# A change to a kernel

A Trainium2 kernel in Tile for eight cores. Each change is traced through the code before it is run; then its result is given, and at the end why.

## The inputs

From the reference program:

~~~python
D_MODEL = 1024
BATCH = 1
SEQ = 512
DEPTH = 2
HEAD_DIM = 64
MIX_WIDTH = D_MODEL
FOURIER_WIDTH = MIX_WIDTH // 2
N_HEADS = (MIX_WIDTH - FOURIER_WIDTH) // HEAD_DIM
N_KV_HEADS = 2
KV_GROUP = N_HEADS // N_KV_HEADS
WINDOW = 128
BLOCK = 128
ROPE_THETA = 10000.0
D_FF = 2816
CONV_WIDTH = 3
EPS = 1e-6
Q_COLS = N_HEADS * HEAD_DIM
KV_COLS = N_KV_HEADS * HEAD_DIM
IN_COLS = FOURIER_WIDTH + Q_COLS + 2 * KV_COLS
kernel_name = "hybrid_fourier_swa_convffn_encoder"
_drawn_inputs = setup_float32
def setup_float32(seed: int = 0) -> dict:
    key = jax.random.key(0)
    ks = jax.random.split(key, 16)
    f32 = jnp.float32
    res_scale = (2.0 * DEPTH) ** -0.5
    def nrm(k, shape, scale):
        return jax.random.normal(k, shape, f32) * scale
    return {
        "x": nrm(ks[0], (BATCH, SEQ, D_MODEL), 1.0),
        "norm1": 1.0 + nrm(ks[1], (DEPTH, D_MODEL), 0.02),
        "w_in": nrm(ks[2], (DEPTH, D_MODEL, IN_COLS), D_MODEL ** -0.5),
        "w_fourier": nrm(ks[3], (DEPTH, FOURIER_WIDTH, FOURIER_WIDTH), FOURIER_WIDTH ** -0.5),
        "b_fourier": nrm(ks[4], (DEPTH, FOURIER_WIDTH), 0.02),
        "q_norm": 1.0 + nrm(ks[5], (DEPTH, HEAD_DIM), 0.02),
        "k_norm": 1.0 + nrm(ks[6], (DEPTH, HEAD_DIM), 0.02),
        "sink": nrm(ks[7], (DEPTH, N_HEADS), 0.5),
        "g_fourier_out": 1.0 + nrm(ks[8], (DEPTH, FOURIER_WIDTH), 0.02),
        "g_attn_out": 1.0 + nrm(ks[9], (DEPTH, Q_COLS), 0.02),
        "w_o": nrm(ks[10], (DEPTH, MIX_WIDTH, D_MODEL), MIX_WIDTH ** -0.5 * res_scale),
        "norm2": 1.0 + nrm(ks[11], (DEPTH, D_MODEL), 0.02),
        "w_up": nrm(ks[12], (DEPTH, D_MODEL, 2 * D_FF), D_MODEL ** -0.5),
        "conv_w": nrm(ks[13], (DEPTH, CONV_WIDTH, 2 * D_FF), CONV_WIDTH ** -0.5),
        "conv_b": nrm(ks[14], (DEPTH, 2 * D_FF), 0.02),
        "w_down": nrm(ks[15], (DEPTH, D_FF, D_MODEL), D_FF ** -0.5 * res_scale),
    }
def setup_float32(seed=0):
    import zlib
    import numpy as np
    out = dict(_drawn_inputs(seed))
    spreads = {}
    factors = {'norm1': 3.169,
     'b_fourier': 3.3,
     'q_norm': 6.724,
     'k_norm': 7.362,
     'sink': 8.0,
     'g_fourier_out': 6.714,
     'g_attn_out': 5.834,
     'norm2': 5.515,
     'conv_b': 5.217}
    for name, (base, spread) in spreads.items():
        noise = np.random.default_rng([zlib.crc32(name.encode()), seed]).standard_normal(out[name].shape)
        drawn = base * np.exp(spread * noise) if base else spread * noise
        out[name] = __import__('jax').numpy.asarray(drawn.astype(out[name].dtype))
    for name, factor in factors.items():
        out[name] = (out[name] * factor).astype(out[name].dtype)
    return out
def setup_inputs():
    return {k: jnp.asarray(v).astype(jnp.bfloat16) for k, v in setup_float32(0).items()}
~~~

## The kernel

This version passes the check below. Parts that the changes do not touch are left out, as marked.

~~~python
import numpy as np
import ml_dtypes
import concourse.bass as bass
from concourse import mybir
BF = mybir.dt.bfloat16
HF = mybir.dt.float16
F32 = mybir.dt.float32
I32 = mybir.dt.int32
ACTF = mybir.ActivationFunctionType
ALU = mybir.AluOpType
ALL = ("core_a", "core_b", "hbm")
GROUPS = [list(range(8))]
# ... lines 13 to 17 left out
def _consts():
# ... lines 19 to 21 left out
    gtok = np.array([[[_tok(r, 4 * p + g) for g in range(4)] for p in range(16)] for r in range(8)]).reshape(128, 4)
    idx = np.arange(n)
    ang = 2.0 * np.pi * ((idx[:, None] * idx[None, :]) % n) / n
    C = np.cos(ang) / np.sqrt(n)
    S = np.sin(ang) / np.sqrt(n)
    dft = np.stack([C, -S], 0).reshape(2, 4, 128, n).transpose(2, 0, 1, 3)
    seq = np.zeros((8, 128, 4, 2, 64), np.float32)
    for r in range(8):
        seq[r, :, :, 0, :] = C[gtok][:, :, own[r]]
        seq[r, :, :, 1, :] = S[gtok][:, :, own[r]]
    d = 64
    inv = 1.0 / (10000.0 ** (np.arange(0, d, 2, dtype=np.float32) / d))
    a = own[:, None, :].astype(np.float32) * inv[None, :, None]
    cos = np.cos(a)
    sin = np.sin(a)
    cos64 = np.concatenate([cos, cos], 1)
    sin64 = np.concatenate([-sin, sin], 1)
    rope = np.stack([np.concatenate([cos64, cos64], 1), np.concatenate([sin64, sin64], 1)], 2)
    natural = own.reshape(-1)
    maskT = np.where(np.abs(own[:, :, None] - natural[None, None, :]) <= 128, 0.0, NEG)
    perm = np.zeros((128, 128))
    for i in range(128):
        j = i + 32 if (i % 64) < 32 else i - 32
        perm[j, i] = 1.0
    blk = np.zeros((128, 128))
    blk[:64, :64] = 1.0 / 64
    blk[64:, 64:] = 1.0 / 64
    eye = np.eye(128)
    dup = np.zeros((128, 128))
    swp = np.zeros((128, 128))
    for i in range(128):
        dup[i % 64, i] = 1.0
        swp[(i % 64 + 32) % 64, i] = 1.0
    mats = np.stack([eye, perm, blk, dup, swp], 1)
    selw = np.zeros((128, 136), np.float32)
    bck = np.zeros((8, 4, 128), np.float32)
    for hh in range(2):
        selw[64 * hh:64 * hh + 64, 8 + hh] = 1.0 / 64
        for j in range(4):
            bck[2 * j + hh, j, 64 * hh:64 * hh + 64] = 1.0
    return {
        "dft": dft.reshape(128, -1).astype(bf),
        "seq": seq.reshape(8 * 128, 512).astype(bf),
        "rope": rope.reshape(8 * 128, 128).astype(np.float32),
        "maskT": maskT.reshape(8 * 64, 512).astype(np.float16),
        "mats": mats.reshape(128, -1).astype(bf),
        "selw": selw.astype(np.float16),
        "bck": bck.reshape(8, -1).astype(np.float16),
    }
def kernel(tc, ins, outs):
    nc = tc.nc
    K = {k: nc.inline_tensor(v, name="cst_" + k) for k, v in _consts().items()}
    out = outs[0]
    pid = nc.sync.partition_id()
    from contextlib import ExitStack
    with ExitStack() as st:
        cp = st.enter_context(tc.sbuf_pool(name="const", bufs=1))
        wp = st.enter_context(tc.sbuf_pool(name="wts", bufs=1))
        ap = st.enter_context(tc.sbuf_pool(name="act", bufs=1))
        tp = st.enter_context(tc.sbuf_pool(name="tmp", bufs=1))
        tq = st.enter_context(tc.sbuf_pool(name="tmp2", bufs=2))
        pools = {t: st.enter_context(tc.psum_pool(name="ps" + t, bufs=n)) for t, n in (("a", 2), ("t", 4), ("b", 1), ("s", 1))}
        def ct(shape, dt, name):
            return cp.tile(shape, dt, name=name)
        dma = nc.sync.dma_start
        mats = ct([128, 5, 128], BF, "mats")
        nc.scalar.dma_start(out=mats[:].rearrange("p a b -> p (a b)"), in_=K["mats"][:, :])
        eye, perm, blk64, dupm, swpm = [mats[:, i, :] for i in range(5)]
        cmat = ct([128, 4, 128], BF, "cmat")
        one1k, one512, one1, epsm = [cmat[:, i, :] for i in range(4)]
        hi = float(ml_dtypes.bfloat16(1e-6))
        for ap_, v in ((one1k, 1.0 / 1024), (epsm, 0.0), (epsm[0:1], hi), (epsm[32:33], 1e-6 - hi),
                       (one512, 1.0 / 512), (one1, 1.0)):
            nc.vector.memset(ap_, v)
        prow1 = ct([16, 128], BF, "prow1")
        nc.scalar.dma_start(out=prow1[:], in_=ins["norm1"][:, :].rearrange("l (k p) -> (l k) p", p=128))
        xr = ct([64, 1024], BF, "xr")
# ... lines 99 to 104 stand in the diff
        for l in range(2):
            W[l]["up"] = wp.tile([128, 8, 2, 352], BF, name=f"wup{l}")
            W[l]["dn"] = wp.tile([128, 3, 1024], BF, name=f"wdn{l}")
        def load_in(l, parts):
            wi = ins["w_in"][l].rearrange("(k p) c -> p k c", p=128)
            res = []
            for nm in parts:
                lo, n = {"kv": (1024, 256), "u": (0, 512), "q": (512, 512)}[nm]
                W[l][nm] = wp.tile([128, 8, n], BF, name="w" + nm)
                for c in range(0, n, 256 if nm == "u" else n):
                    d = 256 if nm == "u" else n
                    res.append(dma(out=W[l][nm][:, :, c:c + d], in_=wi[:, :, lo + c:lo + c + d]))
            return res
        bfp = [ct([128, 512], BF, f"bfp{l}") for l in range(2)]
        for l in range(2):
            nc.gpsimd.memset(bfp[l][:], 0.0)
        def load_f(l):
            W[l]["f"] = wp.tile([128, 4, 512], BF, name="wf")
            return [dma(out=W[l]["f"][:], in_=ins["w_fourier"][l].rearrange("(k p) c -> p k c", p=128)),
                    dma(out=bfp[l][0:1, :], in_=ins["b_fourier"][l:l + 1, :])]
        def load_o(l):
            W[l]["of"] = wp.tile([128, 4, 1024], BF, name="wof")
            W[l]["oa"] = wp.tile([128, 4, 1024], BF, name="woa")
            return [dma(out=W[l]["of"][:], in_=ins["w_o"][l, 0:512, :].rearrange("(k p) c -> p k c", p=128))] + [
                dma(out=W[l]["oa"][64 * hh:64 * hh + 64],
                    in_=ins["w_o"][l, 512 + 256 * hh:768 + 256 * hh, :].rearrange("(i d) c -> d i c", d=64))
                for hh in range(2)]
        def load_up(l, gvs=(0, 1)):
            wu_ = ins["w_up"][l].rearrange("(k p) f -> p k f", p=128)
            return [dma(out=W[l]["up"][:, :, gv, :], in_=wu_[:, :, bass.ds(pid * 352 + 2816 * gv, 352)]) for gv in gvs]
        def load_dn(l):
            wd_ = ins["w_down"][l]
            return [dma(out=W[l]["dn"][:, 0:2, :], in_=wd_[0:256, :].rearrange("(j p) c -> p j c", p=128)),
                    dma(out=W[l]["dn"][0:96, 2, :], in_=wd_[256:352, :])]
        load_in(0, ["kv"])
        prowq = ct([4, 64], BF, "prowq")
        dma(out=prowq[0:2, :], in_=ins["q_norm"][:, :])
# ... lines 142 to 148 stand in the diff
        nc.gpsimd.memset(bck[:], 0.0)
        dma(out=bck[0:8].rearrange("p a b -> p (a b)"), in_=K["bck"][:, :])
        seq = ct([128, 4, 128], BF, "seq")
        dma(out=seq[:].rearrange("p a b -> p (a b)"), in_=K["seq"][bass.ds(pid * 128, 128), :])
        kkt = ct([128, 2, 2, 512], HF, "kkt")
        kk = [[kkt[:, l, hh, :] for hh in range(2)] for l in range(2)]
        qq = ct([128, 2, 4, 64], HF, "qq")
        def load_mask(l):
            return [dma(out=kkt[o, l, hh, :], in_=K["maskT"][bass.ds(pid * 64, 64), :])
                    for hh, o in ((0, slice(64, 128)), (1, slice(0, 64)))]
        load_mask(0)
# ... lines 160 to 179 stand in the diff
        selb_eye = ct([128, 128], HF, "eyh")
        nc.gpsimd.tensor_copy(selb_eye[:], eye)
        for hh, o in ((0, slice(64, 128)), (1, slice(0, 64))):
            nc.gpsimd.tensor_scalar(qq[o, hh], eye[o, o].unsqueeze(1).to_broadcast([64, 4, 64]), -NEG, None, ALU.mult)
        def psum(shape, dt=F32, tag="a"):
            return pools[tag].tile(shape, dt, name="p" + tag, tag=tag)
        def warm(n, tag="t"):
            pw = psum([128, 512], F32, tag)
            for _ in range(n):
                nc.tensor.matmul(pw[:], eye, mats[:, 0:4, :], start=True, stop=True)
        def gate(d):
            tc.add_manual_dep(d.ins, cc.last_trigger.ins.name,
                              mybir.DependencyInfo(mybir.DependencyClass.Sync, mybir.DependencyReason.DATA),
                              reason="bulk load after the send")
        st.enter_context(tc.manual_schedule(engines={mybir.EngineType.PE, mybir.EngineType.Activation}))
        nc.scalar.activation(dum[:, 2:3], ones64[:, 0:1], ACTF.Sqrt)
        xT = ap.tile([128, 8, 64], F32, name="xT0")
        pn_ = psum([128, 16], BF, "s")
        nc.tensor.transpose(pn_[:], prow1[:], eye[0:16, 0:16])
        par1 = ct([128, 16], F32, "par1")
        nc.scalar.copy(par1[:], pn_[:])
        for e in range(2):
            pt = psum([128, 4, 64], BF)
            for k in range(4):
                nc.tensor.transpose(pt[:, k, :], xr[:, 512 * e + 128 * k:512 * e + 128 * k + 128], eye[0:64, 0:64])
            nc.vector.tensor_copy(xT[:, 4 * e:4 * e + 4], pt[:])
        sinkf = ct([128, 8], F32, "sinkf")
        nsink = ct([128, 8], F32, "nsink")
        par = ct([128, 128], F32, "par")
        cpar = ct([128, 6, 8], F32, "cpar")
        ctab = ct([128, 2, 2, 2, 64], F32, "ctab")
        def params_qk():
# ... lines 212 to 225 stand in the diff
                                                0.125 if qi == 0 else 1.0, ALU.mult, ALU.mult)
        def params_rest():
# ... lines 228 to 238 stand in the diff
                for j in range(3):
                    sz = 128 if j < 2 else 96
                    nc.tensor.transpose(pc_[0:sz, 3 * gv + j, :], crow[:, gv, 128 * j:128 * j + sz], eye[0:8, 0:8])
            cv_, pv_ = [t_[:].rearrange("p (g j) c -> p g j c", g=2) for t_ in (cpar, pc_)]
            nc.scalar.copy(cv_[:, :, 0:2], pv_[:, :, 0:2])
            nc.scalar.copy(cv_[0:96, :, 2], pv_[0:96, :, 2])
        def newton(pss, out_dt, name):
            v = tp.tile([128, 64], F32, name="nv_" + name)
            y = tp.tile([128, 64], F32, name="ny_" + name)
            z = tp.tile([128, 64], out_dt, name="nz_" + name)
            t = tp.tile([128, 64], F32, name="nt_" + name)
            V = nc.vector
            V.tensor_scalar(y[:].bitcast(I32), pss.bitcast(I32), -0.5, 1597463007.0, ALU.mult, ALU.add)
            for it in range(2):
                V.tensor_tensor(t[:], y[:], y[:], ALU.mult)
                V.scalar_tensor_tensor(t[:], t[:], -0.5, pss, ALU.mult, ALU.mult)
                V.scalar_tensor_tensor((z if it else y)[:], t[:], 1.5, y[:], ALU.add, ALU.mult)
            return z
        def root(pss, out_dt, name):
            rt = tp.tile([128, 64], F32, name="rt_" + name)
            nc.scalar.activation(rt[:], pss, ACTF.Sqrt)
            z = tp.tile([128, 64], out_dt, name="rz_" + name)
# ... lines 261 to 277 stand in the diff
            if after:
                after()
            h = ap.tile([128, nk, 64], HF, name=hname)
            hk = nk // 2
            for e in range(2):
                sl = slice(hk * e, hk * e + hk)
                nc.vector.tensor_tensor(h[:, sl], xg[:, sl], rs[:].unsqueeze(1).to_broadcast([128, hk, 64]), ALU.mult)
                if each:
                    each(e, h[:, sl])
            return h
        def dummy(f, col):
            nc.scalar.activation(dum[:, col:col + 1], ones64[:, 0:1], f)
        uvs = [ap.tile([64, 642], BF, name=f"uvs{l}") for l in range(2)]
        uvg = [ap.tile([128, 4, 642], BF, name=f"uvg{l}") for l in range(2)]
        ks = [ap.tile([128, 64], HF, name=f"ks{l}") for l in range(2)]
        hg = [ap.tile([128, 2, 8, 4, 64], HF, name=f"hg{l}") for l in range(2)]
        dp = [ap.tile([128, 8, 4, 64], BF, name=f"dp{e}") for e in range(2)]
        dg = [ap.tile([128, 2, 8, 256], BF, name=f"dg{l}") for l in range(2)]
        og = [dg[0][0:64].rearrange("p e r c -> p (e r c)"), hg[0][0:64].rearrange("p e r k c -> p (e r k c)").bitcast(BF)]
        og = [o.rearrange("p (r c) -> p r c", r=8) for o in og]
        shared = [t for l in range(2) for t in (uvg[l][:], kk[l][0][0:64], kk[l][1][64:128], hg[l][:], dg[l][:])]
        cc = st.enter_context(tc.collective(replica_groups=GROUPS, shared_outs=shared, sems=20))
        semi = iter(cc.sems)
        def bcast(dst, src, **kw):
            s = next(semi)
            inc = cc.remote_dma_broadcast_einops(dst, src, remote_sem=s, **kw)
            cc.wait_inc(s, inc, acquire=[dst])
        for l in range(2):
# ... lines 306 to 312 stand in the diff
                nc.scalar.activation(sq[:], psx[:], ACTF.Square)
                nc.scalar.copy(kb[:], psx[:])
                t1 = tp.tile([128, n, 64], F32, name=f"t1_{n}")
                t2 = tp.tile([128, n, 64], F32, name=f"t2_{n}")
                cb = [ctab[:, l, qi, cs, :].unsqueeze(1).to_broadcast([128, n, 64]) for cs in range(2)]
                nc.vector.tensor_tensor(t1[:], kb[:], cb[0], ALU.mult)
                def sums():
                    pss = psum([128, 64], F32, "s")
                    nc.tensor.matmul(pss[:], epsm, ones64[:], start=True, stop=False)
                    for i in range(n):
                        nc.tensor.matmul(pss[:], sumw(i), sq[:, i, :], start=False, stop=(i == n - 1))
                    prot = psum([128, n, 64], F32, "t")
                    nc.tensor.matmul(prot[:].rearrange("p a b -> p (a b)"), perm, kb[:].rearrange("p a b -> p (a b)"),
                                     start=True, stop=True)
                    nc.vector.tensor_tensor(t2[:], prot[:], cb[1], ALU.mult)
                    nc.vector.tensor_tensor(t1[:], t1[:], t2[:], ALU.add)
                    return pss
                return t1, sums
# ... lines 331 to 347 stand in the diff
            if l == 0:
                for d in load_rest():
                    gate(d)
            else:
                for d in load_o(1) + load_up(1, (1,)) + load_dn(1):
                    gate(d)
            for e in range(2):
                psu = psum([64, 256], F32, "t")
                for k in range(8):
# ... lines 357 to 394 stand in the diff
                pS = psum([128, 512])
# ... lines 396 to 409 stand in the diff
                for hh in range(2):
                    nc.tensor.matmul(t_[:, 256 * hh:256 * hh + 256],
                                     kk[l][hh].rearrange("p (q g) -> p g q", g=4)[:, g],
                                     qq[:, hh].rearrange("p a b -> p (a b)"), start=(hh == 0), stop=False)
                pT.append(t_)
            scores(0)
            scores(1)
            scoresT(0)
            scoresT(1)
            scores(2)
            neg_max(0)
            scoresT(2)
# ... lines 422 to 427 stand in the diff
                    for cs in range(2):
                        nc.tensor.matmul(psf[:, m, :], dft[m // 2][:, cs, c, 128 * (m % 2):128 * (m % 2) + 128],
# ... lines 430 to 453 stand in the diff
                for hh in range(2):
                    for p in range(2):
                        nc.tensor.matmul(pY[:, p, hh, :], PT[g][:, 256 * hh + 128 * p:256 * hh + 128 * p + 128],
                                         uvg[l][:, g, 512 + 65 * hh:577 + 65 * hh],
                                         start=(g == 0 and hh == 0 and p == 0),
                                         stop=(g == 3 and hh == 1 and p == 1))
            den = tp.tile([128, 2, 2], F32, name="den")
            nc.vector.tensor_tensor(den[:], pY[:, :, :, 64], es[:].rearrange("q (hh p) -> q p hh", p=2), ALU.add)
            nc.vector.reciprocal(den[:], den[:])
            yq = tp.tile([128, 2, 2, 64], HF, name="yq")
            nc.vector.tensor_tensor(yq[:], pY[:, :, :, 0:64], den[:].unsqueeze(3).to_broadcast([128, 2, 2, 64]), ALU.mult)
            yas = []
            for c in range(2):
                ya = psum([128, 4, 64], HF, "t")
                for p in range(2):
                    nc.tensor.transpose(ya[:, 2 * p:2 * p + 2, :].rearrange("p a b -> p (a b)"),
                                        yq[:, p].rearrange("q h d -> q (h d)"), selb_eye[:])
                yas.append(ya)
            yan = ap.tile([128, 4, 64], HF, name="yan")
            nc.vector.tensor_tensor(yan[:], yas[0][:], par[:, 40 + 4 * l:44 + 4 * l].unsqueeze(2).to_broadcast([128, 4, 64]),
                                    ALU.mult)
            sqa = tp.tile([128, 4, 64], BF, name="sq4")
            nc.scalar.activation(sqa[:], yas[1][:], ACTF.Square)
            pso = psum([128, 8, 64], F32, "b")
            for m in range(8):
                for c in range(4):
                    nc.tensor.matmul(pso[:, m, :], w["of"][:, c, 128 * m:128 * m + 128], yfn[:, c, :],
                                     start=(c == 0), stop=(c == 3))
                if m == 3:
                    pss = psum([128, 64], F32, "s")
                    nc.tensor.matmul(pss[:], epsm, ones64[:], start=True, stop=False)
                    for k in range(4):
                        nc.tensor.matmul(pss[:], one512, sqa[:, k, :], start=False, stop=(k == 3))
                    ra = root(pss[:], F32, "a")
            xf = ap.tile([128, 8, 64], F32, name="xf")
            nc.vector.tensor_tensor(xf[:], xT[:], pso[:], ALU.add)
            x2 = ap.tile([128, 8, 64], F32, name="x2")
            ta = tp.tile([128, 8, 64], F32, name="ta")
            for e in range(2):
                pso = psum([128, 4, 64], F32, "a")
                for m in range(4):
                    for c in range(4):
                        m0 = 512 * e + 128 * m
                        nc.tensor.matmul(pso[:, m, :], w["oa"][:, c, m0:m0 + 128], yan[:, c, :],
                                         start=(c == 0), stop=(c == 3))
                sl = slice(4 * e, 4 * e + 4)
                nc.vector.tensor_tensor(ta[:, sl], pso[:], ra[:].unsqueeze(1).to_broadcast([128, 4, 64]), ALU.mult)
# ... lines 501 to 513 stand in the diff
            def up(ti, e):
                j, gv = tiles[ti]
                sz = 128 if j < 2 else 96
                if e == 0:
                    pu[ti] = psum([128, 512], F32, "t")
                for k in range(4):
                    nc.tensor.matmul(pu[ti][0:sz, :], w["up"][:, 4 * e + k, gv, 128 * j:128 * j + sz], hv[:, e, k],
                                     start=(e == 0 and k == 0), stop=(e == 1 and k == 3))
            acts, cvs = [], {}
            def conv(ti):
                j, gv = tiles[ti]
                sz = 128 if j < 2 else 96
                p_ = pu[ti]
                cp_ = cpar[0:sz, 3 * gv + j, :]
                ctap = [cp_[:, 3 * l + t:3 * l + t + 1] for t in range(3)]
                t = tq.tile([128, 512], F32, name="cv%d" % gv)
                nc.scalar.activation(t[0:sz, :], p_[0:sz, :], ACTF.Identity, bias=cp_[:, 6 + l:7 + l], scale=ctap[1])
                nc.vector.scalar_tensor_tensor(t[0:sz, 1:512], p_[0:sz, 0:511], ctap[0],
                                               t[0:sz, 1:512], ALU.mult, ALU.add)
                nc.vector.scalar_tensor_tensor(t[0:sz, 0:511], p_[0:sz, 1:512], ctap[2],
                                               t[0:sz, 0:511], ALU.mult, ALU.add)
                if gv == 0:
                    cvs[j] = t
                else:
                    sg = tq.tile([128, 512], F32, name="sg")
                    nc.scalar.activation(sg[0:sz, :], cvs[j][0:sz, :], ACTF.Silu)
                    cvs[j] = sg
                    at = tp.tile([128, 512], BF, name=f"at{j}")
                    eng = nc.vector if j == 2 else nc.gpsimd
                    eng.tensor_tensor(at[0:sz, :], cvs[j][0:sz, :], t[0:sz, :], ALU.mult)
                    acts.append(at)
            for ti in range(3):
                up(ti, 0)
            for ti in range(3):
                up(ti, 1)
                conv(ti)
            for ti in range(3, 6):
                up(ti, 0)
                up(ti, 1)
                conv(ti)
            dummy(ACTF.Sqrt, 2)
            pds = {}
            def down(m, js):
                if js[0] == 0:
                    pds[m] = psum([128, 512], F32, "aabstttt"[m])
                for j in js:
                    sz = 128 if j < 2 else 96
                    nc.tensor.matmul(pds[m][:], w["dn"][0:sz, j, 128 * m:128 * m + 128], acts[j][0:sz, :],
                                     start=(j == 0), stop=(j == 2))
            def evac(m):
                dst = dp[m // 4][:].rearrange("p s m (h f) -> p m h s f", h=2)[:, m % 4]
                src = pds[m][:].rearrange("p (h s f) -> p h s f", h=2, s=8)
                if m % 2:
                    nc.vector.tensor_copy(dst, src)
                else:
                    nc.scalar.copy(dst, src)
            def a2a(e):
                bcast(dg[l][:, e], dp[e][:].rearrange("p s m f -> p s (m f)"), rearrange="R p S c -> S p R c")
            for m in range(7):
                down(m, (0, 1))
            for m in range(8):
                down(m, (2,) if m < 7 else (0, 1, 2))
                evac(m)
                if m == 3:
                    a2a(0)
            a2a(1)
            xT = ap.tile([128, 8, 64], F32 if l == 0 else BF, name=f"xT{l + 1}")
            for k0, k1 in ((0, 4), (4, 6), (6, 8)):
                e, n, c0 = k0 // 4, k1 - k0, 64 * (k0 % 4)
                px = psum([128, n, 64], F32, "a" if e else "b")
                for r in range(8):
                    nc.tensor.matmul(px[:].rearrange("p a b -> p (a b)"), eye, dg[l][:, e, r, c0:c0 + 64 * n],
                                     start=(r == 0), stop=(r == 7))
                sl = slice(k0, k1)
                nc.vector.tensor_tensor(xT[:, sl], x2[:, sl], px[:], ALU.add)
                if l == 0:
                    if e == 0:
                        warm(5)
                    continue
                po = psum([64, 128 * n], BF, "t")
                for k in range(n):
                    nc.tensor.transpose(po[:, 128 * k:128 * k + 128], xT[:, k0 + k, :], eye)
# ... lines 596 to 603 left out
~~~

## The check

Each version is built for the chip and then run in the instruction-level simulator with its race detector on. The run must end, and the outputs must be finite and agree with the reference within bounds. A version can fail by a data race, a semaphore race, a deadlock, NaN or inf, wrong values, a read of memory that it has not written, or a refusal by the build. The simulator fills memory that was never written with NaN and refuses most reads of bytes that still belong to an earlier tile. Tile gives a tile its slot at its first write; tiles of one tag take their slots in the order in which the code first writes them, while other ready work may be reordered; a deadlock over slots is found when the kernel is built.

## Change 1, to the kernel above

~~~diff
--- before.py
+++ after.py
@@ -99,6 +99,7 @@
         x2d = ins["x"][0]
         for h in range(2):
             dma(out=xr[32 * h:32 * h + 32, :], in_=x2d[bass.ds(pid * 32 + 256 * h, 32), :])
+        prow2 = ct([16, 128], BF, "prow2")
         prow = ct([128, 128], BF, "prow")
         nc.gpsimd.memset(prow[:], 0.0)
         W = [{}, {}]
@@ -142,7 +143,7 @@
         dma(out=prowq[2:4, :], in_=ins["k_norm"][:, :])
         rope = ct([128, 2, 64], F32, "rope")
         dma(out=rope[:].rearrange("p a b -> p (a b)"), in_=K["rope"][bass.ds(pid * 128, 128), :])
-        load_in(0, ["u", "q"])
+        load_in(0, ["q", "u"])
         selw = ct([128, 136], HF, "selw")
         dma(out=selw[:], in_=K["selw"][:, :])
         bck = ct([128, 4, 128], HF, "bck")
@@ -160,20 +161,22 @@
         sinkb = ct([128, 16], BF, "sinkb")
         sk = ins["sink"].tensor if hasattr(ins["sink"], "tensor") else ins["sink"]
         dma(out=sinkb[:], in_=bass.AP(tensor=sk, offset=0, ap=[[0, 128], [1, 16]]))
-        dma(out=prow[32:40, :], in_=ins["g_fourier_out"][:, :].rearrange("l (k p) -> (l k) p", p=128))
-        for l in range(2):
-            for hh in range(2):
-                dma(out=prow[40 + 4 * l:44 + 4 * l, 64 * hh:64 * hh + 64],
-                    in_=ins["g_attn_out"][l, 256 * hh:256 * hh + 256].rearrange("(i d) -> i d", d=64))
-        dma(out=prow[16:32, :], in_=ins["norm2"][:, :].rearrange("l (k p) -> (l k) p", p=128))
+        dft = [ct([128, 2, 4, 256], BF, f"dft{e}") for e in range(2)]
         crow = ct([8, 2, 352], BF, "crow")
-        dma(out=crow[0:6], in_=ins["conv_w"][:, :, :].rearrange("l t (g c) -> (l t) g c", g=2)[:, :, bass.ds(pid * 352, 352)])
-        dma(out=crow[6:8], in_=ins["conv_b"][:, :].rearrange("l (g c) -> l g c", g=2)[:, :, bass.ds(pid * 352, 352)])
-        dft = [ct([128, 2, 4, 256], BF, f"dft{e}") for e in range(2)]
         def load_rest():
             r = [dma(out=dft[e][:], in_=K["dft"][:, :].rearrange("p (a b c) -> p a b c", a=2, b=4)[:, :, :, 256 * e:256 * e + 256])
                  for e in range(2)]
-            return r + load_f(0) + load_o(0) + load_up(0) + load_dn(0)
+            r += load_f(0)
+            r.append(dma(out=prow[32:40, :], in_=ins["g_fourier_out"][:, :].rearrange("l (k p) -> (l k) p", p=128)))
+            for l in range(2):
+                for hh in range(2):
+                    r.append(dma(out=prow[40 + 4 * l:44 + 4 * l, 64 * hh:64 * hh + 64],
+                                 in_=ins["g_attn_out"][l, 256 * hh:256 * hh + 256].rearrange("(i d) -> i d", d=64)))
+            r += load_o(0)
+            r.append(dma(out=prow2[:], in_=ins["norm2"][:, :].rearrange("l (k p) -> (l k) p", p=128)))
+            r.append(dma(out=crow[0:6], in_=ins["conv_w"][:, :, :].rearrange("l t (g c) -> (l t) g c", g=2)[:, :, bass.ds(pid * 352, 352)]))
+            r.append(dma(out=crow[6:8], in_=ins["conv_b"][:, :].rearrange("l (g c) -> l g c", g=2)[:, :, bass.ds(pid * 352, 352)]))
+            return r + load_up(0) + load_dn(0)
         ones64 = ct([128, 64], BF, "ones64")
         nc.vector.memset(ones64[:], 1.0)
         dum = ct([128, 4], F32, "dum")
@@ -212,14 +215,14 @@
             parq = ct([64, 4], BF, "parq")
             pp_ = psum([64, 4], BF, "t")
             nc.tensor.transpose(pp_[:], prowq[:], eye[0:4, 0:4])
-            nc.scalar.copy(parq[:], pp_[:])
+            nc.vector.tensor_copy(parq[:], pp_[:])
             pq_ = psum([128, 2, 4], F32, "t")
             for a_ in range(2):
                 nc.tensor.matmul(pq_[:, a_, :], (dupm, swpm)[a_][0:64, :], parq[:], start=True, stop=True)
             gq = ct([128, 2, 4], F32, "gq")
-            nc.scalar.copy(gq[:], pq_[:])
+            nc.vector.tensor_copy(gq[:], pq_[:])
             for l in range(2):
-                for qi in range(2):
+                for qi in (1, 0):
                     for cs in range(2):
                         nc.gpsimd.tensor_scalar(ctab[:, l, qi, cs, :], rope[:, cs, :],
                                                 gq[:, cs, 2 * qi + l:2 * qi + l + 1],
@@ -228,11 +231,16 @@
             for i2 in range(2):
                 hs = slice(64 * i2, 64 * i2 + 64)
                 src = sinkb[hs].rearrange("p (c i) -> p i c", i=2)[:, i2]
-                nc.scalar.copy(sinkf[hs], src)
-                nc.scalar.mul(nsink[hs], src, -1.0)
+                nc.vector.tensor_copy(sinkf[hs], src)
+                nc.vector.tensor_scalar(nsink[hs], src, -1.0, None, ALU.mult)
             pp_ = psum([128, 128], BF, "t")
             nc.tensor.transpose(pp_[:], prow[:], eye)
-            nc.scalar.copy(par[:], pp_[:])
+            nc.vector.tensor_copy(par[:], pp_[:])
+        par2 = ct([128, 16], F32, "par2")
+        def params_norm2():
+            pp_ = psum([128, 16], BF, "t")
+            nc.tensor.transpose(pp_[:], prow2[:], eye[0:16, 0:16])
+            nc.vector.tensor_copy(par2[:], pp_[:])
         def params_conv():
             pc_ = psum([128, 6, 8], BF, "t")
             for gv in range(2):
@@ -261,17 +269,26 @@
             with nc.allow_low_precision(reason="the factor is a matmul operand"):
                 nc.vector.reciprocal(z[:], rt[:])
             return z
-        def norm(src, nk, ones, g, hname, rs_fn=root, nwarm=0, after=None, each=None, parts=None):
+        def norm(src, nk, ones, g, hname, rs_fn=root, nwarm=0, after=None, each=None, parts=None, pre=None, dve=False):
             sq = tp.tile([128, nk, 64], BF, name="sq" + str(nk))
+            if dve:
+                yc = tp.tile([128, nk, 64], HF, name="yc")
+                nc.vector.tensor_copy(yc[:], src)
+                src = yc[:]
             xg = tp.tile([128, nk, 64], F32, name="xg" + str(nk))
             pss = psum([128, 64], F32, "s")
             nc.tensor.matmul(pss[:], epsm, ones64[:], start=True, stop=False)
             for k0, k1 in parts or ([(0, 4)] if nk == 4 else [(0, 4), (4, 8)]):
                 sl, hk = slice(k0, k1), k1 - k0
-                nc.scalar.activation(sq[:, sl], src[:, sl], ACTF.Square)
+                if dve:
+                    nc.vector.tensor_tensor(sq[:, sl], src[:, sl], src[:, sl], ALU.mult)
+                else:
+                    nc.scalar.activation(sq[:, sl], src[:, sl], ACTF.Square)
                 (nc.gpsimd if nk == 8 else nc.vector).tensor_tensor(xg[:, sl], src[:, sl], g[:, sl].unsqueeze(2).to_broadcast([128, hk, 64]), ALU.mult)
                 for k in range(k0, k1):
                     nc.tensor.matmul(pss[:], ones, sq[:, k, :], start=False, stop=(k == nk - 1))
+            if pre:
+                pre()
             if nwarm:
                 warm(nwarm)
             rs = rs_fn(pss[:], F32, "n")
@@ -306,7 +323,8 @@
             w = W[l]
             uv65 = uvs[l][:, 512:642].rearrange("t (h c) -> t h c", h=2)
             nc.gpsimd.memset(uv65[:, :, 64:65], 1.0)
-            h = norm(xT[:], 8, one1k, par1[:, 8 * l:8 * l + 8], "h1", nwarm=4, parts=[(0, 4), (4, 6), (6, 8)] if l else None)
+            h = norm(xT[:], 8, one1k, par1[:, 8 * l:8 * l + 8], "h1", nwarm=4, parts=[(0, 4), (4, 6), (6, 8)] if l else None,
+                     pre=None if l else params_qk)
             def rotate(psx, n, qi, sumw):
                 kb = tp.tile([128, n, 64], HF, name=f"kb{n}")
                 sq = tp.tile([128, n, 64], HF, name=f"sqk{n}")
@@ -331,17 +349,32 @@
             psk = psum([128, 1, 64])
             for k in range(8):
                 nc.tensor.matmul(psk[:, 0, :], w["kv"][:, k, 0:128], h[:, k, :], start=(k == 0), stop=(k == 7))
-            if l == 0:
-                params_qk()
             tk, ksums = rotate(psk, 1, 1, lambda i: blk64)
             psv = psum([64, 2, 64], F32, "b")
-            for k in range(8):
-                nc.tensor.matmul(psv[:].rearrange("t a b -> t (a b)"), h[:, k, :], w["kv"][:, k, 128:256],
-                                 start=(k == 0), stop=(k == 7))
-            pssk = ksums()
+            def v_proj():
+                for k in range(8):
+                    nc.tensor.matmul(psv[:].rearrange("t a b -> t (a b)"), h[:, k, :], w["kv"][:, k, 128:256],
+                                     start=(k == 0), stop=(k == 7))
+            if l == 0:
+                v_proj()
+            psq = psum([128, 4, 64])
+            for i in range(4):
+                if i == 2 * l:
+                    pssk = ksums()
+                    rk = root(pssk[:], F32, "k")
+                    nc.vector.tensor_tensor(ks[l][:], tk[:, 0, :], rk[:], ALU.mult)
+                for hh in range(2):
+                    c0 = 256 * hh + 64 * i
+                    for k in range(8):
+                        nc.tensor.matmul(psq[64 * hh:64 * hh + 64, i, :], w["q"][:, k, c0:c0 + 64],
+                                         h[:, k, :], start=(k == 0), stop=(k == 7))
+            tq_, qsums = rotate(psq, 4, 0, lambda i: selw[:, 8 - 2 * i:136 - 2 * i])
+            if l == 1:
+                v_proj()
+            pssq = qsums()
             nc.scalar.copy(uv65[:, :, 0:64], psv[:])
-            rk = root(pssk[:], F32, "k")
-            nc.vector.tensor_tensor(ks[l][:], tk[:, 0, :], rk[:], ALU.mult)
+            rq = root(pssq[:], HF, "q")
+            dummy(ACTF.Exp, 3)
             for hh in range(2):
                 hs = slice(64 * hh, 64 * hh + 64)
                 bcast(kk[l][hh][hs, :].rearrange("p (r f) -> p r f", r=8), ks[l][hs, :], repeat="R p f -> S p R f")
@@ -357,38 +390,17 @@
                     nc.tensor.matmul(psu[:], h[:, k, :], w["u"][:, k, 256 * e:256 * e + 256], start=(k == 0), stop=(k == 7))
                 if e == 0:
                     nc.scalar.copy(uvs[l][:, 0:256], psu[:])
+                    pbk = psum([128, 4, 64], F32, "t")
+                    for i in range(4):
+                        nc.tensor.matmul(pbk[:, i, :], bck[:, i, :], rq[:], start=True, stop=True)
+                    for hh in range(2):
+                        hs = slice(64 * hh, 64 * hh + 64)
+                        nc.vector.tensor_tensor(qq[hs, hh], tq_[hs], pbk[hs], ALU.mult)
                 else:
                     nc.vector.tensor_copy(uvs[l][:, 256:512], psu[:])
+                    warm(3, "a")
                 cs_ = slice(0, 256) if e == 0 else slice(256, 642)
                 bcast(uvg[l][:, :, cs_], uvs[l][:, cs_], repeat="R (p g) c -> S (R p) g c", sizes={"g": 4})
-            psq = psum([128, 4, 64])
-            for i in range(4):
-                for hh in range(2):
-                    c0 = 256 * hh + 64 * i
-                    for k in range(8):
-                        nc.tensor.matmul(psq[64 * hh:64 * hh + 64, i, :], w["q"][:, k, c0:c0 + 64],
-                                         h[:, k, :], start=(k == 0), stop=(k == 7))
-            tq_, qsums = rotate(psq, 4, 0, lambda i: selw[:, 8 - 2 * i:136 - 2 * i])
-            warm(3, "a")
-            pssq = qsums()
-            rq = root(pssq[:], HF, "q")
-            dummy(ACTF.Exp, 3)
-            warm(3, "a")
-            pbk = psum([128, 4, 64], F32, "t")
-            for i in range(4):
-                nc.tensor.matmul(pbk[:, i, :], bck[:, i, :], rq[:], start=True, stop=True)
-            for hh in range(2):
-                hs = slice(64 * hh, 64 * hh + 64)
-                nc.vector.tensor_tensor(qq[hs, hh], tq_[hs], pbk[hs], ALU.mult)
-            if l == 0:
-                params_rest()
-            psz = psum([128, 4, 128], F32, "b")
-            for c in range(4):
-                for g in range(4):
-                    nc.tensor.matmul(psz[:, c, :], uvg[l][:, g, 128 * c:128 * c + 128], seq[:, g, :],
-                                     start=(g == 0), stop=(g == 3))
-            zt = tp.tile([128, 4, 128], BF, name="zt")
-            nc.scalar.copy(zt[:], psz[:])
             mx = tp.tile([128, 4], F32, name="mx")
             def scores(ix):
                 hh, p = ix // 2, ix % 2
@@ -396,14 +408,15 @@
                 nc.tensor.matmul(pS[:], qq[:, hh, 2 * p:2 * p + 2, :], kk[l][hh], start=True, stop=True)
                 nc.vector.tensor_reduce(mx[:, ix:ix + 1], pS[:], mybir.AxisListType.X, ALU.max)
             mb = tp.tile([128, 4], BF, name="mb")
+            mf = tp.tile([128, 4], F32, name="mf")
             D = tp.tile([128, 4, 128], BF, name="D")
             es = tp.tile([128, 4], F32, name="es")
             def neg_max(hh):
                 cs_ = slice(2 * hh, 2 * hh + 2)
-                nc.vector.scalar_tensor_tensor(mb[:, cs_], mx[:, cs_], -1.0, nsink[:, 4 * l + 2 * hh:4 * l + 2 * hh + 2],
+                nc.vector.scalar_tensor_tensor(mf[:, cs_], mx[:, cs_], -1.0, nsink[:, 4 * l + 2 * hh:4 * l + 2 * hh + 2],
                                                ALU.mult, ALU.min)
-                nc.vector.tensor_tensor(D[:, cs_], eye.unsqueeze(1).to_broadcast([128, 2, 128]),
-                                        mb[:, cs_].unsqueeze(2).to_broadcast([128, 2, 128]), ALU.mult)
+                for ix in range(2 * hh, 2 * hh + 2):
+                    nc.scalar.activation(D[:, ix, :], eye, ACTF.Copy, scale=mf[:, ix:ix + 1])
             pT = []
             def scoresT(g):
                 t_ = psum([128, 512], F32, "t")
@@ -422,6 +435,24 @@
             scoresT(3)
             scores(3)
             neg_max(1)
+            nc.vector.tensor_copy(mb[:], mf[:])
+            nc.vector.tensor_tensor(es[:], sinkf[:, 4 * l:4 * l + 4], mb[:], ALU.add)
+            nc.scalar.activation(es[:], es[:], ACTF.Exp)
+            psz = psum([128, 4, 128], F32, "b")
+            for c in range(4):
+                for g in range(4):
+                    nc.tensor.matmul(psz[:, c, :], uvg[l][:, g, 128 * c:128 * c + 128], seq[:, g, :],
+                                     start=(g == 0), stop=(g == 3))
+            zt = tp.tile([128, 4, 128], BF, name="zt")
+            nc.vector.tensor_copy(zt[:], psz[:])
+            PT = []
+            def exps(gs):
+                for g in gs:
+                    nc.tensor.matmul(pT[g][:], one1, D[:].rearrange("p a b -> p (a b)"), start=False, stop=True)
+                    P = tp.tile([128, 512], BF, name=f"PT{g}")
+                    nc.scalar.activation(P[:], pT[g][:], ACTF.Exp)
+                    PT.append(P)
+            exps(range(4))
             psf = psum([128, 4, 64], F32, "b")
             for m in range(4):
                 for c in range(4):
@@ -430,24 +461,16 @@
                                          zt[:, c, 64 * cs:64 * cs + 64], start=(c == 0 and cs == 0),
                                          stop=(c == 3 and cs == 1))
             fb = tp.tile([128, 4, 64], BF, name="fb")
-            nc.scalar.copy(fb[:], psf[:])
-            nc.vector.tensor_tensor(es[:], sinkf[:, 4 * l:4 * l + 4], mb[:], ALU.add)
-            nc.scalar.activation(es[:], es[:], ACTF.Exp)
-            PT = []
-            def exps(gs):
-                for g in gs:
-                    nc.tensor.matmul(pT[g][:], one1, D[:].rearrange("p a b -> p (a b)"), start=False, stop=True)
-                    P = tp.tile([128, 512], BF, name=f"PT{g}")
-                    nc.scalar.activation(P[:], pT[g][:], ACTF.Exp)
-                    PT.append(P)
-            exps(range(4))
+            nc.vector.tensor_copy(fb[:], psf[:])
+            if l == 0:
+                params_rest()
             psy = psum([128, 4, 64], F32, "b")
             for m in range(4):
                 nc.tensor.matmul(psy[:, m, :], bfp[l][:, 128 * m:128 * m + 128], ones64[:], start=True, stop=False)
                 for c in range(4):
                     nc.tensor.matmul(psy[:, m, :], w["f"][:, c, 128 * m:128 * m + 128], fb[:, c, :],
                                      start=False, stop=(c == 3))
-            yfn = norm(psy[:], 4, one512, par[:, 32 + 4 * l:36 + 4 * l], "yfn", rs_fn=newton,
+            yfn = norm(psy[:], 4, one512, par[:, 32 + 4 * l:36 + 4 * l], "yfn", rs_fn=newton, dve=True,
                        after=lambda: dummy(ACTF.Sqrt, 2))
             pY = psum([128, 2, 2, 65], F32, "a")
             for g in range(4):
@@ -501,13 +524,13 @@
                 nc.vector.tensor_tensor(x2[:, sl], xf[:, sl], ta[:, sl], ALU.add)
             def send(e, hs):
                 bcast(hg[l][:, e], hs, repeat="R p k f -> S p R k f")
-            norm(x2[:], 8, one1k, par[:, 16 + 8 * l:24 + 8 * l], "h2", nwarm=8, each=send,
+            norm(x2[:], 8, one1k, par2[:, 8 * l:8 * l + 8], "h2", nwarm=6, each=send, pre=None if l else params_norm2,
                  after=lambda: dummy(ACTF.Silu, 0))
             if l == 0:
-                for d in load_in(1, ["kv", "u", "q"]) + load_mask(1) + load_f(1) + load_up(1, (0,)):
+                for d in load_in(1, ["kv", "q", "u"]) + load_mask(1) + load_f(1) + load_up(1, (0,)):
                     gate(d)
                 params_conv()
-            warm(8)
+            warm(4)
             hv = hg[l][:].rearrange("p e r k (h f) -> p e k h r f", h=2)
             tiles = [(j, gv) for j in range(3) for gv in range(2)]
             pu = {}
~~~

### Trace

1. The diff in order.
 - `prow2` [16,128] is added.
 - `load_in(0, ["q", "u"])` reverses the order.
 - The `prow`, `prow2` and `crow` loads move into `load_rest()`, which is gated.
 - `params_qk` copies on the vector engine, with `for qi in (1, 0)`.
 - `params_rest` writes `sinkf`, `nsink` and `par` on the vector engine; `params_norm2` writes `par2`.
 - `norm` gains `pre` and `dve`, and a tile `yc`.
 - The q projection (tag `a`), `qsums` (tags `s` and `t`) and `rq` move before the K sends, and `v_proj` (tag `b`) is ordered by layer.
 - `pbk` (tag `t`) moves into the u loop, and warms are changed.
 - `params_rest()` and `psz` leave the place before the scores.
 - `mf` is added, and `D` is made by four scalar activations.
 - `es`, `psz`, `zt` and the exps are reordered; `params_rest()` is called after `fb`.
 - Norm 2 takes `par2` and `pre=params_norm2`.

2. Moved loads. Who fills `prow` before `params_rest` transposes it? `nc.gpsimd.memset(prow[:], 0.0)` covers all 128 rows, then `load_rest` fills rows 32 to 47: 32:40 from `g_fourier_out`, 40:44 and 44:48 in two column halves from `g_attn_out`. Rows 16:32 stay zero, and `par` columns 16 to 31 have no remaining reader, since norm 2 takes `par2[:, 8 * l:8 * l + 8]`. `prow2[:]` gets 2 × 8 = 16 rows in one load, so all of it is written. `crow[0:6]` and `crow[6:8]` fill its 8 rows before `params_conv`. `load_rest` runs in layer 0 after the K sends, and `params_norm2` comes later in the code. These close.

3. `params_qk` inside `norm`. `pre()` follows the last sum matmul; `pss` (tag `s`, one slot) is still live, while `pp_` and `pq_` take tag `t`. No second `s` tile is opened before `rs_fn(pss[:], ...)` reads it. `prowq` is loaded by ungated DMAs on 0:2 and 2:4. `ctab` is written before `rotate(psk, ...)` reads `ctab[:, l, qi, cs, :]`; both `qi` values are still covered. Vector copies from PSUM into `parq` and `gq` are legal, because the PSUM page of the Trainium skill lets VectorE read PSUM. Closed.

4. Projections. Tag `a` has two slots: `psk`, then `psq`. For l = 0, i = 0 runs `ksums()` first, then eight groups of q matmuls; for l = 1, `ksums()` runs at i = 2, after four groups of `psq` have already stopped. Tag `s`: the norm's `pss` was read by `root`, the K `pss` is read by `rk`, then the Q `pss` is opened. The readers come before the next opening in code order, so PE and ACT in program order do not block each other. Tag `b`: `psv` is read by `nc.scalar.copy(uv65[:, :, 0:64], psv[:])` before `psz`. `rq` is made before `pbk` uses it. For the first u trip, `psu` and `pbk` take tag `t`; each has its reader right after it. Closed.

5. Tag `t` across attention. `scoresT(0)` to `scoresT(3)` hold all four slots until the Exp in `exps`. Between them only `pS` (tag `a`) and `psz` (tag `b`) are opened. `params_rest` needs tag `t` for `pp_`; its call after `exps(range(4))` finds slots that the Exps free. `psz` to `psf` to `psy` in the single `b` slot: `zt` reads the first, `fb` the second. No slot cycle is found.

6. New operands. `nc.scalar.activation(D[:, ix, :], eye, ACTF.Copy, scale=mf[:, ix:ix + 1])` takes a per-partition scale; the ScalarE page of the Trainium skill gives scale as an immediate or a [128,1] operand. `D` takes `mf` rounded to bf16, and `mb` is the bf16 copy used by `es`, so both agree. With `dve=True`, `src` becomes `yc` in SBUF, fully written by `tensor_copy(yc[:], src)` before the square and `xg` read it. Closed.

7. The moved `params_rest()` leaves a question: who writes `nsink` before layer 0's `neg_max`? The definition's body holds
 `nc.vector.tensor_copy(sinkf[hs], src)` and
 `nc.vector.tensor_scalar(nsink[hs], src, -1.0, None, ALU.mult)`.
 For i2 = 0 they write partitions 0 to 63, for i2 = 1 partitions 64 to 127. The creation lines `sinkf = ct([128, 8], F32, "sinkf")` and `nsink = ct(...)` only declare the tiles. No other printed line writes either name, and neither is cleared by a memset.

8. Running layer 0 in code order: the old call `if l == 0: params_rest()` stood before `psz`, ahead of `scores(0)`; it is removed. The order now is `scores(0)`, `scores(1)`, `scoresT(0)`, `scoresT(1)`, `scores(2)`, `neg_max(0)`. With hh = 0, `cs_` is 0:2 and the instruction reads `nsink[:, 0:2]` through `scalar_tensor_tensor(mf[:, cs_], mx[:, cs_], -1.0, nsink[...], ALU.mult, ALU.min)`. `neg_max(1)` then reads `nsink[:, 2:4]`, and `es` reads `sinkf[:, 0:4]`. Only after `exps(range(4))` and `fb` comes the new `if l == 0: params_rest()`.

9. Could the vector engine be reordered so that the write goes first? Vector is not among the manually scheduled engines, but dependences are recorded in the order the code issues accesses: the read at `neg_max(0)` precedes the write, so the later write is ordered behind the read. The write also takes its place after work that depends on this read: `neg_max` feeds `D`, `D` feeds `exps`, and the following transpose in `params_rest` on PE comes after those matmuls. Nothing supplies `nsink` beforehand. In layer 1 the values exist, but layer 0 comes first.

10. Remaining places: sends per layer are 2 K, 2 u, 2 h and 2 all-to-all, with 3 more for the output in layer 1, 19 in all against `sems=20`, unchanged in number. `qq` in layer 1 is written after layer 0's reads. `load_in(1, ["kv", "q", "u"])` changes only order. Nothing else stands out.

11. Weighing: the read of `nsink` in layer 0 precedes every write of that tile and does so on every schedule; `sinkf` follows in the same way. The forecast is a read of never-written memory, met first at `neg_max(0)`.

Verdict before the run: it reads memory that it has not written, or goes out of bounds (chance of passing: 3 in 100).

### Result

The version read memory that it had not written, or went out of bounds.

~~~text
concourse.bass_interp.WorkerFailure: Worker process crashed during simulation: 2 (exit code 1), 3 (exit code 1), 6 (exit code 1), 7 (exit code 1), 8 (exit code 1)
Worker 2 raised RuntimeError: Attempt to read data for sbuf tensor nsink_204 (id: 38) accessed memory that's uninitialized
(The other workers' errors are in this exception's `raised`, and on stderr.)
~~~

## Trying a fix

Steps 7 to 9 found it: the uninitialized `nsink_204` in worker 2's message is layer 0's `nsink[:, 0:2]` at `neg_max(0)`. Steps 7 to 9 found it: a repair can write `nsink` and `sinkf` before the scores, while the `prow` transpose, with its gated loads, stays late.

~~~diff
--- before.py
+++ after.py
@@ -228,5 +228,5 @@
                                                 gq[:, cs, 2 * qi + l:2 * qi + l + 1],
                                                 0.125 if qi == 0 else 1.0, ALU.mult, ALU.mult)
-        def params_rest():
+        def params_sink():
             for i2 in range(2):
                 hs = slice(64 * i2, 64 * i2 + 64)
@@ -234,4 +234,5 @@
                 nc.vector.tensor_copy(sinkf[hs], src)
                 nc.vector.tensor_scalar(nsink[hs], src, -1.0, None, ALU.mult)
+        def params_rest():
             pp_ = psum([128, 128], BF, "t")
             nc.tensor.transpose(pp_[:], prow[:], eye)
@@ -402,4 +403,6 @@
                 cs_ = slice(0, 256) if e == 0 else slice(256, 642)
                 bcast(uvg[l][:, :, cs_], uvs[l][:, cs_], repeat="R (p g) c -> S (R p) g c", sizes={"g": 4})
+            if l == 0:
+                params_sink()
             mx = tp.tile([128, 4], F32, name="mx")
             def scores(ix):
~~~

Both halves of `sinkf` and `nsink` are now written from the ungated `sinkb` before `neg_max(0)` and `es`, and layer 1 keeps the values. The patch adds no tile, PSUM slot or semaphore. `par` is still written before the Fourier norm reads it. What remains is a fault hidden behind the early stop, such as the Copy activation with a tensor scale or the rearranged sends; none is found in the printed lines. Chance of passing: 86 in 100.

The patched version read memory that it had not written, or went out of bounds.

~~~text
concourse.bass_interp.WorkerFailure: Worker process crashed during simulation: 1 (exit code 1), 2 (exit code 1), 3 (exit code 1), 4 (exit code 1), 5 (exit code 1), 6 (exit code 1), 7 (exit code 1), 8 (exit code 1)
Worker 1 raised RuntimeError: Attempt to read data for sbuf tensor par2_208 (id: 42) accessed memory that's uninitialized
(The other workers' errors are in this exception's `raised`, and on stderr.)
~~~

### A second try, on top of the first

The first fault is gone: layer 0 no longer stops at `nsink`, and another read that it hid now shows. Worker 1 reads `par2_208` before it is written. Norm 2 receives `g` as `par2[:, 8 * l:8 * l + 8]` and `pre=params_norm2`. Inside `norm`, the loop over `parts` forms `xg` from `g[:, sl]`, and `if pre: pre()` stands after that loop. In layer 0 both gpsimd multiplies therefore precede the only write of `par2`, the vector copy in `params_norm2`. The change set this off by handing it in as `pre`. The repair must issue `params_norm2` before layer 0's norm 2. Moving `pre()` ahead of the loop would also shift `params_qk`, which is safe where it stands: `ctab` is first read in `rotate`. `par1` and `par` are written before their norms.

~~~diff
--- before.py
+++ after.py
@@ -528,5 +528,7 @@
             def send(e, hs):
                 bcast(hg[l][:, e], hs, repeat="R p k f -> S p R k f")
-            norm(x2[:], 8, one1k, par2[:, 8 * l:8 * l + 8], "h2", nwarm=6, each=send, pre=None if l else params_norm2,
+            if l == 0:
+                params_norm2()
+            norm(x2[:], 8, one1k, par2[:, 8 * l:8 * l + 8], "h2", nwarm=6, each=send,
                  after=lambda: dummy(ACTF.Silu, 0))
             if l == 0:
~~~

The transpose of `prow2` and the copy into all 16 columns of `par2` now precede layer 0's `xg` multiplies, and layer 1 reuses the values. The transpose takes one `t` slot; the four `pT` tiles and both `ya` tiles already have their readers issued, so no slot cycle arises. `prow2` is loaded in `load_rest`, well before. No other parameter tile is found read before its write; a wrong value or a race in the later code remains possible. Chance of passing: 88 in 100.

The patched version passed the check.

The passing run confirms both halves of the repair together: the first try's hunks ended the `nsink` stop, and the last hunk ended the `par2` stop. The patched version was not run on a chip. The patch cures both faults. It gives up `pre` for norm 2, so the `prow2` transpose no longer follows that norm's sum matmuls on PE. Calling `pre()` before the loop in `norm` is another place to mend, untested.

## Why change 1 failed

A dependence follows the order in which the code issues accesses, so a write issued after a read waits behind it and cannot supply it. Before the change the old call of `params_rest()` stood ahead of the scores, and that protected both sink tiles. The check's rule that unwritten memory may as a rule not be read turns the late write into a stop.

The second fault falls under the same rule: a callback fills a tile in time only if the callee invokes it before its own first read of that tile. Before the change norm 2's weights were columns of `par`, filled much earlier in layer 0.

A chip would be harmed (not run): nothing clears `nsink` or `sinkf`, so layer 0 would build the shift and the sink term of the softmax from leftover bytes.

The trace in hindsight. Steps 7 and 8 decided it: the writers of `nsink`, then the call order.

One closing is false: step 10 says "Nothing else stands out". Step 2's "These close" holds for the loads, which the patched version keeps, but neither it nor step 3, which follows `pre` only with `params_qk`, asks whether `par2` is written before it is read. That second fault lay behind the first stop, and the first try's run met it. The first try's remark that no hidden fault is found in the printed lines missed it too: the call with `pre` and the loop that reads `g` are both printed.

Step 9's argument through PE does not hold: the writes of `sinkf` and `nsink` take only `sinkb` as input and stand before the transpose in `params_rest`, so that transpose does not order them. Its first argument, the ordering of the write behind the read, suffices.

To carry over. When a helper that fills a parameter tile is moved or passed as a callback, find the first read of each tile it writes, in the first layer, including reads inside the callee before the callback is invoked.
